# Sliding-window attention of layer 1: queries and keys packed over 128 partitions, and the score products, their PSUM placement and their readout rearranged to match

A Trainium2 kernel in raw Bass, reviewed for correctness before it was run.

## The reference

~~~python
import math
import jax, jax.numpy as jnp
from jax import lax
import numpy as np
D_MODEL = 1024
BATCH = 1
SEQ = 512
DEPTH = 2
CHUNK = 64
N_MIXERS = 2
N_SSD_LAYERS = (DEPTH + 1) // 2
N_SWA_LAYERS = DEPTH // 2
EPS = 1e-6
D_FF = 4 * D_MODEL
SSD_HEAD_DIM = 64
SSD_INNER = (3 * D_MODEL) // 2
SSD_HEADS = SSD_INNER // SSD_HEAD_DIM
SSD_GROUPS = 4
SSD_STATE = 128
SSD_CONV = 4
SSD_GN = SSD_GROUPS * SSD_STATE
SSD_CONV_DIM = SSD_INNER + 2 * SSD_GN
SSD_IN = SSD_INNER + SSD_CONV_DIM + SSD_HEADS
SWA_HEAD_DIM = 64
SWA_Q_HEADS = D_MODEL // SWA_HEAD_DIM
SWA_KV_HEADS = 4
SWA_WINDOW = 128
SWA_WINDOW_CHUNKS = SWA_WINDOW // CHUNK
SWA_Q_WIDTH = SWA_Q_HEADS * SWA_HEAD_DIM
SWA_KV_WIDTH = SWA_KV_HEADS * SWA_HEAD_DIM
SWA_IN = SWA_Q_WIDTH + 2 * SWA_KV_WIDTH
MEM_TOKENS = 256
MEM_HEADS = 4
MEM_HEAD_DIM = 128
MEM_WIDTH = MEM_HEADS * MEM_HEAD_DIM
REL_BUCKETS = 32
REL_MAX_DIST = 128
kernel_name = "hybrid_ssd_swa_sink_memxattn_trunk"
def rmsnorm(x, g):
    xf = x.astype(jnp.float32)
    y = xf * lax.rsqrt(jnp.mean(xf * xf, axis=-1, keepdims=True) + EPS)
    return (y * g.astype(jnp.float32)).astype(x.dtype)
def causal_depthwise_conv(x, w, b):
    k = w.shape[0]
    c = x.shape[-1]
    y = lax.conv_general_dilated(x, w[:, None, :].astype(x.dtype), window_strides=(1,),
                                 padding=[(k - 1, 0)],
                                 dimension_numbers=("NWC", "WIO", "NWC"),
                                 feature_group_count=c)
    return y + b.astype(x.dtype)
def ssd_chunked_scan(xh, dt, A, Bm, Cm):
    b, s = xh.shape[:2]
    nc = s // CHUNK
    r = SSD_HEADS // SSD_GROUPS
    f32 = jnp.float32
    X = (xh.astype(f32) * dt[..., None]).reshape(b, nc, CHUNK, SSD_GROUPS, r, SSD_HEAD_DIM)
    dA = (dt * A).reshape(b, nc, CHUNK, SSD_GROUPS, r)
    Bc = Bm.astype(f32).reshape(b, nc, CHUNK, SSD_GROUPS, SSD_STATE)
    Cc = Cm.astype(f32).reshape(b, nc, CHUNK, SSD_GROUPS, SSD_STATE)
    cs = jnp.cumsum(dA, axis=2)
    causal = jnp.tril(jnp.ones((CHUNK, CHUNK), dtype=bool))[None, None, :, :, None, None]
    seg = cs[:, :, :, None] - cs[:, :, None, :]
    Lmat = jnp.exp(jnp.where(causal, seg, -jnp.inf))
    CB = jnp.einsum("bclgn,bcsgn->bclsg", Cc, Bc)
    y_diag = jnp.einsum("bclsgr,bcsgrp->bclgrp", CB[..., None] * Lmat, X)
    decay_states = jnp.exp(cs[:, :, -1:] - cs)
    states = jnp.einsum("bclgn,bclgrp->bcgrpn", Bc, X * decay_states[..., None])
    chunk_decay = jnp.exp(cs[:, :, -1])
    def step(h, inp):
        dec, st = inp
        return dec[..., None, None] * h + st, h
    h0 = jnp.zeros((b, SSD_GROUPS, r, SSD_HEAD_DIM, SSD_STATE), f32)
    _, prev = lax.scan(step, h0, (jnp.moveaxis(chunk_decay, 1, 0), jnp.moveaxis(states, 1, 0)))
    prev = jnp.moveaxis(prev, 0, 1)
    y_off = jnp.einsum("bclgn,bcgrpn->bclgrp", Cc, prev) * jnp.exp(cs)[..., None]
    return (y_diag + y_off).reshape(b, s, SSD_HEADS, SSD_HEAD_DIM)
def ssd_mixer(zxbcdt, conv_w, conv_b, dt_bias, A_log, D_skip, gate_norm):
    b, s = zxbcdt.shape[:2]
    z = zxbcdt[..., :SSD_INNER]
    xBC = zxbcdt[..., SSD_INNER:SSD_INNER + SSD_CONV_DIM]
    dt_raw = zxbcdt[..., SSD_INNER + SSD_CONV_DIM:]
    xBC = jax.nn.silu(causal_depthwise_conv(xBC, conv_w, conv_b))
    xh = xBC[..., :SSD_INNER].reshape(b, s, SSD_HEADS, SSD_HEAD_DIM)
    Bm = xBC[..., SSD_INNER:SSD_INNER + SSD_GN].reshape(b, s, SSD_GROUPS, SSD_STATE)
    Cm = xBC[..., SSD_INNER + SSD_GN:].reshape(b, s, SSD_GROUPS, SSD_STATE)
    dt = jax.nn.softplus((dt_raw + dt_bias).astype(jnp.float32))
    A = -jnp.exp(A_log.astype(jnp.float32))
    y = ssd_chunked_scan(xh, dt, A, Bm, Cm)
    y = y + D_skip.astype(jnp.float32)[:, None] * xh.astype(jnp.float32)
    y = y.reshape(b, s, SSD_INNER) * jax.nn.silu(z.astype(jnp.float32))
    yg = y.reshape(b, s, SSD_GROUPS, SSD_INNER // SSD_GROUPS)
    yg = yg * lax.rsqrt(jnp.mean(yg * yg, axis=-1, keepdims=True) + EPS)
    y = yg.reshape(b, s, SSD_INNER) * gate_norm.astype(jnp.float32)
    return y.astype(zxbcdt.dtype)
def t5_bucket(rel):
    nb = REL_BUCKETS // 2
    max_exact = nb // 2
    base = jnp.where(rel > 0, nb, 0)
    n = jnp.abs(rel)
    large = max_exact + (jnp.log(jnp.maximum(n, 1).astype(jnp.float32) / max_exact)
                         / math.log(REL_MAX_DIST / max_exact) * (nb - max_exact)).astype(jnp.int32)
    large = jnp.minimum(large, nb - 1)
    return base + jnp.where(n < max_exact, n, large)
def swa_sink_attention(q, k, v, sinks, rel_bias):
    b, s = q.shape[:2]
    nc = s // CHUNK
    g = SWA_Q_HEADS // SWA_KV_HEADS
    band = SWA_WINDOW_CHUNKS * CHUNK
    pad = band - CHUNK
    qb = q.reshape(b, nc, CHUNK, SWA_KV_HEADS, g, SWA_HEAD_DIM)
    kp = jnp.pad(k, ((0, 0), (pad, 0), (0, 0), (0, 0)))
    vp = jnp.pad(v, ((0, 0), (pad, 0), (0, 0), (0, 0)))
    kb = jnp.concatenate([kp[:, w * CHUNK:w * CHUNK + s].reshape(b, nc, CHUNK, SWA_KV_HEADS, SWA_HEAD_DIM)
                          for w in range(SWA_WINDOW_CHUNKS)], axis=2)
    vb = jnp.concatenate([vp[:, w * CHUNK:w * CHUNK + s].reshape(b, nc, CHUNK, SWA_KV_HEADS, SWA_HEAD_DIM)
                          for w in range(SWA_WINDOW_CHUNKS)], axis=2)
    scores = jnp.einsum("bcqkgd,bcjkd->bkgcqj", qb, kb,
                        preferred_element_type=jnp.float32) * (SWA_HEAD_DIM ** -0.5)
    qi = jnp.arange(CHUNK)[:, None]
    kj = jnp.arange(band)[None, :]
    bucket = t5_bucket((kj - pad) - qi)
    bias = jnp.transpose(rel_bias.astype(jnp.float32)[bucket], (2, 0, 1))
    scores = scores + bias.reshape(SWA_KV_HEADS, g, CHUNK, band)[None, :, :, None]
    key_pos = jnp.arange(nc)[:, None] * CHUNK - pad + jnp.arange(band)[None, :]
    valid = (key_pos >= 0)[None, None, None, :, None, :]
    scores = jnp.where(valid, scores, -jnp.inf)
    sink = sinks.astype(jnp.float32).reshape(1, SWA_KV_HEADS, g, 1, 1, 1)
    m = jnp.maximum(jnp.max(scores, axis=-1, keepdims=True), sink)
    p = jnp.exp(scores - m)
    denom = jnp.sum(p, axis=-1, keepdims=True) + jnp.exp(sink - m)
    p = (p / denom).astype(v.dtype)
    out = jnp.einsum("bkgcqj,bcjkd->bcqkgd", p, vb)
    return out.reshape(b, s, SWA_Q_WIDTH)
def memory_cross_attention(q_flat, mem_kv):
    b, s = q_flat.shape[:2]
    q = q_flat.reshape(b, s, MEM_HEADS, MEM_HEAD_DIM)
    mk = mem_kv[..., :MEM_WIDTH].reshape(b, -1, MEM_HEADS, MEM_HEAD_DIM)
    mv = mem_kv[..., MEM_WIDTH:].reshape(b, -1, MEM_HEADS, MEM_HEAD_DIM)
    sc = jnp.einsum("bshd,bmhd->bhsm", q, mk, preferred_element_type=jnp.float32) * (MEM_HEAD_DIM ** -0.5)
    p = jax.nn.softmax(sc, axis=-1).astype(mv.dtype)
    return jnp.einsum("bhsm,bmhd->bshd", p, mv).reshape(b, s, MEM_WIDTH)
def squared_relu_mlp(u, w_up, w_down):
    return jnp.square(jax.nn.relu(u @ w_up)) @ w_down
def setup_inputs(seed: int = 0) -> dict:
    key = jax.random.key(seed)
    ks = jax.random.split(key, 32)
    f32 = jnp.float32
    def nrm(k, shape, scale):
        return jax.random.normal(k, shape, f32) * scale
    def gain(k, shape):
        return 1.0 + 0.02 * jax.random.normal(k, shape, f32)
    dt0 = jnp.exp(jax.random.uniform(ks[5], (N_SSD_LAYERS, SSD_HEADS), f32,
                                     math.log(1e-3), math.log(1e-1)))
    return {
        "x": nrm(ks[0], (BATCH, SEQ, D_MODEL), 1.0),
        "mem": nrm(ks[1], (BATCH, MEM_TOKENS, D_MODEL), 1.0),
        "ssd_w_in": nrm(ks[2], (N_SSD_LAYERS, D_MODEL, SSD_IN + MEM_WIDTH), D_MODEL ** -0.5),
        "ssd_conv_w": nrm(ks[3], (N_SSD_LAYERS, SSD_CONV, SSD_CONV_DIM), SSD_CONV ** -0.5),
        "ssd_conv_b": nrm(ks[4], (N_SSD_LAYERS, SSD_CONV_DIM), 0.02),
        "ssd_dt_bias": dt0 + jnp.log(-jnp.expm1(-dt0)),
        "ssd_A_log": jnp.log(jax.random.uniform(ks[6], (N_SSD_LAYERS, SSD_HEADS), f32, 1.0, 16.0)),
        "ssd_D": gain(ks[7], (N_SSD_LAYERS, SSD_HEADS)),
        "ssd_gate_norm": gain(ks[8], (N_SSD_LAYERS, SSD_INNER)),
        "ssd_w_out": nrm(ks[9], (N_SSD_LAYERS, SSD_INNER + MEM_WIDTH, D_MODEL), (SSD_INNER + MEM_WIDTH) ** -0.5),
        "swa_w_in": nrm(ks[10], (N_SWA_LAYERS, D_MODEL, SWA_IN + MEM_WIDTH), D_MODEL ** -0.5),
        "swa_sinks": nrm(ks[11], (N_SWA_LAYERS, SWA_Q_HEADS), 0.5),
        "swa_w_out": nrm(ks[12], (N_SWA_LAYERS, SWA_Q_WIDTH + MEM_WIDTH, D_MODEL), (SWA_Q_WIDTH + MEM_WIDTH) ** -0.5),
        "rel_bias": nrm(ks[13], (REL_BUCKETS, SWA_Q_HEADS), 0.5),
        "mem_norm": gain(ks[14], (DEPTH, D_MODEL)),
        "w_mem_kv": nrm(ks[15], (DEPTH, D_MODEL, 2 * MEM_WIDTH), D_MODEL ** -0.5),
        "norm_mix_pre": gain(ks[16], (DEPTH, D_MODEL)),
        "norm_mix_post": gain(ks[17], (DEPTH, D_MODEL)),
        "norm_mlp_pre": gain(ks[18], (DEPTH, D_MODEL)),
        "norm_mlp_post": gain(ks[19], (DEPTH, D_MODEL)),
        "w_up": nrm(ks[20], (DEPTH, D_MODEL, D_FF), D_MODEL ** -0.5),
        "w_down": nrm(ks[21], (DEPTH, D_FF, D_MODEL), D_FF ** -0.5),
    }
def reference(x, mem, ssd_w_in, ssd_conv_w, ssd_conv_b, ssd_dt_bias, ssd_A_log, ssd_D,
              ssd_gate_norm, ssd_w_out, swa_w_in, swa_sinks, swa_w_out, rel_bias,
              mem_norm, w_mem_kv, norm_mix_pre, norm_mix_post, norm_mlp_pre, norm_mlp_post,
              w_up, w_down):
    b, s = x.shape[:2]
    h = x
    for i in range(DEPTH):
        j = i // N_MIXERS
        mem_kv = rmsnorm(mem, mem_norm[i]) @ w_mem_kv[i]
        u = rmsnorm(h, norm_mix_pre[i])
        if i % N_MIXERS == 0:
            proj = u @ ssd_w_in[j]
            y_mix = ssd_mixer(proj[..., :SSD_IN], ssd_conv_w[j], ssd_conv_b[j], ssd_dt_bias[j],
                              ssd_A_log[j], ssd_D[j], ssd_gate_norm[j])
            y_mem = memory_cross_attention(proj[..., SSD_IN:], mem_kv)
            w_out = ssd_w_out[j]
        else:
            proj = u @ swa_w_in[j]
            q = proj[..., :SWA_Q_WIDTH].reshape(b, s, SWA_Q_HEADS, SWA_HEAD_DIM)
            k = proj[..., SWA_Q_WIDTH:SWA_Q_WIDTH + SWA_KV_WIDTH].reshape(b, s, SWA_KV_HEADS, SWA_HEAD_DIM)
            v = proj[..., SWA_Q_WIDTH + SWA_KV_WIDTH:SWA_IN].reshape(b, s, SWA_KV_HEADS, SWA_HEAD_DIM)
            y_mix = swa_sink_attention(q, k, v, swa_sinks[j], rel_bias)
            y_mem = memory_cross_attention(proj[..., SWA_IN:], mem_kv)
            w_out = swa_w_out[j]
        mixed = jnp.concatenate([y_mix, y_mem], axis=-1) @ w_out
        h = h + rmsnorm(mixed, norm_mix_post[i])
        f = squared_relu_mlp(rmsnorm(h, norm_mlp_pre[i]), w_up[i], w_down[i])
        h = h + rmsnorm(f, norm_mlp_post[i])
    return h
_drawn_inputs = setup_inputs
def setup_inputs(seed=0):
    import zlib
    import numpy as np
    out = dict(_drawn_inputs(seed))
    spreads = {}
    factors = {'ssd_D': 30.753,
     'ssd_gate_norm': 3.814,
     'swa_sinks': 26.293,
     'mem_norm': 8.0,
     'norm_mix_post': 3.111,
     'norm_mlp_pre': 3.383,
     'norm_mlp_post': 3.557,
     'rel_bias': 8.0}
    for name, (base, spread) in spreads.items():
        noise = np.random.default_rng([zlib.crc32(name.encode()), seed]).standard_normal(out[name].shape)
        drawn = base * np.exp(spread * noise) if base else spread * noise
        out[name] = __import__('jax').numpy.asarray(drawn.astype(out[name].dtype))
    for name, factor in factors.items():
        out[name] = (out[name] * factor).astype(out[name].dtype)
    return out
~~~

## The kernel before

This version passed the check below.

Parts that the change does not touch are left out, as marked.

~~~python
import math
from contextlib import ExitStack
import numpy as np
import concourse.bass as bass
from concourse import mybir
F32 = mybir.dt.float32
F32R = mybir.dt.float32r
ALU = mybir.AluOpType
ACT = mybir.ActivationFunctionType
AX = mybir.AxisListType
P = 128
T, D, FF, M = 512, 1024, 4096, 256
KT, NT, MT = D // P, T // P, M // P
EPS = 1e-6
HD, SH, SG, SR = 64, 24, 4, 6
SI = SH * HD
XBC = SI + 2 * SG * P
TAPS = 4
C_DT, C_QM0 = SI + XBC, SI + XBC + SH
QH, KVH, CH = 16, 4, 64
NCH = T // CH
MH = 4
NBUCKET, REL = 32, 192
LOOK = 3
WARM = 20
B_GRP = (0, 3, 5, 7)
B_C = 1
B_Z = (2, 4, 6)
G_Z = 3
B_Q0, N_Q0 = 8, 8
B_MEM, N_MEM = 9, 9
B_W0, N_W0 = 13, 13
B_F0, N_F0 = 17, 15
B_KV, N_KV = 33, 27
B_QA, N_QA = 34, 28
B_QB, N_QB = 35, 29
# ... lines 37 to 39 left out
N_PANELS = 4 * (B_F1 + 16)
ARENA = 211968
U_AT = 93
POOL = 83456
R_RAW, R_ABS, R_E, R_1E, R_LN, R_E1, R_T, R_Q, R_DT, R_DA, R_CS, R_AFT, R_TOT, R_A = range(14)
R_SUM, R_AFTDT = R_E, R_1E
U_MEM = [8, 16]
U0 = [None, 0, 24, 32, 40]
UNITS = NT * SG
UNIT_START = (10, 12, 14, 17, 20, 22, 25, 28, 30, 33, 36, 38, 41, 44, 46, 49)
UNIT_AT = {p: v for v, p in enumerate(UNIT_START)}
CONV_IN = {1: 0, 2: 1, 4: 2, 6: 3, 8: 4}
MEM_AT = {29 + 11 * i + r: (i, r) for i in range(2) for r in range(4)}
Y0_SLOT = {(44 + f, 0): f for f in range(9)} | {(53, 2): 9, (54, 0): 10, (54, 1): 11}
MA_STEP = {(53, 1): 0, (54, 0): 1, (54, 3): 2, (55, 2): 3, (56, 1): 4, (57, 0): 5, (57, 2): 6, (58, 0): 7}
# ... lines 55 to 66 left out
W_FIRST = {1: 0, 2: 1}
W_TURN = {6 + 2 * u: u for u in range(2 * NCH)}
W_LAST = 38
Q_OUT = {14: 0, 16: 1}
QM_OUT = {30: 0, 32: 1}
M_FIRST = (38, 39)
M_TURN = {41 + n: n for n in range(2 * MH)}
M_LAST = 50
# ... lines 75 to 81 left out
def build(nc, a, out):
    ctx = ExitStack()
    with ctx:
        def sem(name):
            return ctx.enter_context(nc.semaphore(name))
        base = (nc.sbuf_base + 31) // 32 * 32
        ctx.enter_context(nc.sbuf_tensor("arena", [P, ARENA // 4], F32))
# ... lines 89 to 151 left out
        csT = put("csT", [NT * SH, P], F32, 91.5)
        csrow = [put(f"csrow{i}", [P, SR, P], F32, 63 + 3 * i) for i in range(3)]
        xtok = [put(f"xtok{i}", [P, 512], F32, 72 + 2 * i) for i in range(2)]
        Kseg = put("Kseg", [P, SR, P], F32, 76)
        DI = put("DI", [P, SR, P], F32, 79)
        CBm = put("CBm", [P, P], F32, 82)
        Xdec = [put(f"Xdec{i}", [P, SR, HD], F32, 82.5 + 1.5 * i) for i in range(2)]
        yoff = put("yoff", [P, SR * HD], F32, 85.5)
        yacc = put("yacc", [P, SR * HD], F32, 87)
        ysq = put("ysq", [P, SR * HD], F32, 88.5)
        state = put("state", [P, SR, HD], F32, 90)
        mp0 = [put(f"mp0{i}", [P, 2, M], F32, U_AT + 24 + 2 * i) for i in range(2)]
        mpT0 = [put(f"mpT0{i}", [P, MT, T], F32, U_AT + 4 * i) for i in range(2)]
        ymhi0 = put("ymhi0", [P, MH, T], F32R, 72)
        ymlo0 = put("ymlo0", [P, MH, T], F32R, 80)
        Y0_AT = (56, 40, 44, 32, 36, 48, 52, 24, 28, 60, 64, 68)
        y0hi = [put(f"y0hi{f}", [P, T], F32R, at0) for f, at0 in enumerate(Y0_AT)]
        y0lo = [put(f"y0lo{f}", [P, T], F32R, at0 + 2) for f, at0 in enumerate(Y0_AT)]
        o0 = put("o0", [P, NT, 512], F32, 0)
        g_post = put("g_post", [P, D], F32, 8)
        g_pre = put("g_pre", [P, D], F32, 12)
        sq = [put(f"sq{i}", [P, T], F32, 16 + 2 * i) for i in range(2)]
        junk = put("junk", [P, D], F32, 16)
        og = [put(f"og{i}", [P, 512], F32, 20 + 2 * i) for i in range(2)]
        u_tok = put("u_tok", [P, D], F32, 88)
        hidhi = put("hidhi", [P, 4, 4, T], F32R, 24)
        hidlo = put("hidlo", [P, 4, 4, T], F32R, 56)
        kT = put("kT", [CH, KVH, T], F32, 0)
        V = put("V", [P, NT, KVH * CH], F32, 8)
        V2 = put("V2", [P, NT, KVH * CH], F32, 12)
        qmT1 = put("qmT1", [P, MH, T], F32, 16)
        y1hi = put("y1hi", [P, 8, T], F32R, 24)
        y1lo = put("y1lo", [P, 8, T], F32R, 40)
        qT = put("qT", [CH, QH // 2, NCH, 2, CH], F32, 56)
        mp1 = [put(f"mp1{i}", [P, 2, M], F32, 108 + 2 * i) for i in range(2)]
        ymhi1 = put("ymhi1", [P, MH, T], F32R, 56)
        ymlo1 = put("ymlo1", [P, MH, T], F32R, 64)
        pT = [nc.alloc_sbuf_tensor_at(f"pT{i}", [P, 4, 2, CH], F32, offset=kv_at + 8192 + 2048 * i)
              for i in range(2)]
        mpT1 = [put(f"mpT1{i}", [P, MT, T], F32, 116 + 4 * i) for i in range(2)]
        bias = nc.alloc_sbuf_tensor_at("bias", [P, 8, P], F32, offset=kv_at)
        satt = nc.alloc_sbuf_tensor_at("satt", [P, 6, 64], F32, offset=small_at)
        sc = [nc.alloc_sbuf_tensor_at("sc0", [P, 4, P], F32, offset=small_at + 2048),
              put("sc1", [P, 4, P], F32, 90)]
        g_mem, g_mix_pre = ([par[:, 16 * j + 8 * i:16 * j + 8 * i + 8] for i in range(2)] for j in range(2))
        g_gate = par[:, 32:44]
        conv_w = par[:, 92:172].rearrange("p (w c) -> p w c", w=TAPS)
        conv_b = par[:, 172:192]
        def channels(o):
            return [16, 17, 18, 19] if o == 1 else [3 * max(o - 1, 0) + x for x in range(3)] + [12 + max(o - 1, 0)]
        G = [ctx.enter_context(nc.psum_tensor(f"G{i}", [P, 512], F32)) for i in range(4)]
        X = [ctx.enter_context(nc.psum_tensor(f"X{i}", [P, 512], F32)) for i in range(4)]
        BM = [X[0], X[2], X[1], X[3]]
        U_BANK = [(G[0], G[1]), (G[2], G[3]), (G[0], G[1]), (X[2], X[3])]
        N_F = (N_F0, N_F1)
        N_OUT = (N_W0, N_F0 + 10, N_W1, N_F1 + 10)
        F_DOWN = (F_W0, F_F0 + 9, F_W1, F_F1 + 9)
        E_OUT = (4 * B_W0 + 8, 4 * B_F0 + 56, 4 * B_W1 + 6, 4 * B_F1 + 56)
        E_NORM = (4 * B_W0 + 16, 4 * B_F0 + 64, 4 * B_W1 + 12, 4 * B_F1 + 64)
        raw_in = [sem(f"raw_in{i}") for i in range(2)]
        raw_b_in = [sem(f"raw_b_in{i}") for i in range(2)]
# ... lines 213 to 259 left out
        skew = nc.dram_tensor("bias_rows", (QH, CH * REL), F32, kind="Internal").ap()
        cs_rows = nc.dram_tensor("cs_rows", (UNITS, SR * P), F32, kind="Internal").ap()
# ... lines 262 to 268 left out
        def _(sp):
            def load(src, blk, q):
                if not (isinstance(blk, int) and 4 * blk + q < 2):
                    sp.wait_ge(lo_done, 4 * blk + q - 1)
                sp.dma_start(raw[q % 2][:, :, :], src).then_inc(raw_in[q % 2], 16)
            def view(w, c0, groups):
                return w[:, c0:c0 + 512 * groups].rearrange("(q k p) (j n) -> q j p k n", k=2, p=P, n=512)
            def cols(c0, n):
                return a["ssd_w_in"][0][:, c0:c0 + n].rearrange("(q k p) n -> q p k n", k=2, p=P)
            def load_group(g, q):
# ... lines 279 to 361 left out
            for n in range(12):
                load(v[n % 6, n // 6], B_W1 + n // 4, n % 4)
                if n == 7:
                    sp.wait_ge(a_o, 2 * NCH)
                    gains("norm_mix_post", "norm_mlp_pre", 1, 1)
            mlp(1, B_F1)
# ... lines 368 to 425 left out
        def _(act):
# ... lines 427 to 438 left out
            def ahead(blk, qs=range(4)):
                for q in qs:
                    hi(blk + (q + LOOK) // 4, (q + LOOK) % 4)
            def token_rms(t, src, junk):
                act.activation(junk, src, ACT.Square, accum_out=tok_rms[:, 0, t:t + 1]).then_inc(tok_sq, 1)
                act.wait_ge(tok_sq, t + 1)
                act.activation(tok_rms[:, 1, t:t + 1], tok_rms[:, 0, t:t + 1], ACT.Sqrt, bias=eps[:, 0:1],
# ... lines 446 to 520 left out
            def conv_out(o, n):
                for b, ch in enumerate(channels(o)):
# ... lines 523 to 526 left out
                    act.activation(conv[b][:, :], G[b][:, :], ACT.Identity, scale=conv_w[:, TAPS - 1, ch:ch + 1],
                                   bias=conv_b[:, ch:ch + 1]).then_inc(bank_free[b], 1)
            def conv_tanh(o, b0):
                if b0 == 2:
# ... lines 531 to 564 left out
            def first_steps(blk, q):
# ... lines 566 to 593 left out
                elif (blk, q) == (2, 0):
                    act.wait_ge(rel_mm, 1)
                    act.activation(rel_t[:, :], X[3][0:QH, 256:256 + REL], ACT.Copy).then_inc(rel_sb, 1)
                elif (blk, q) == (4, 2):
                    act.wait_ge(rel_sb, 1)
                    act.dma_start(skew.rearrange("h (q r) -> h q r", r=REL),
                                  rel_t[:, :].unsqueeze(1).to_broadcast([QH, CH, REL])).then_inc(rel_out, 16)
                    act.dma_start(sink_row[:, :], a["swa_sinks"].to_broadcast([P, QH])).then_inc(sink_in, 16)
            def panel(p, next_panel=None):
                v = UNIT_AT.get(p - 3)
# ... lines 604 to 629 left out
            for blk in range(B_W0):
# ... lines 631 to 642 left out
                elif blk == B_Q0:
                    act.wait_ge(xbc_done, 20)
                    for b in range(4):
                        group_ready(act, N_Q0, 4 * B_Q0 + 4, b)
                        act.activation(qmT0[:, b, :], G[b][:, :], ACT.Copy,
                                       scale=float(P) ** -0.5).then_inc(bank_free[b], 1)
            def mixer_out_panel(q):
                todo = (B_W0 + q // 4, (q % 4,))
# ... lines 651 to 669 left out
            def bias_rows():
# ... lines 671 to 673 left out
                for s in range(2):
                    act.dma_start(bias[CH * s:CH * s + CH, :, :], rowsv[s][:, :, 0:P]).then_inc(bias_in, 16)
            def first_squares(m, src):
                for t in range(NT):
                    if m % 2 == 0:
# ... lines 679 to 794 left out
                act.wait_ge(panel_done, 4 * B_KV + 4)
                act.activation(V[:, 2 + t, :], X[1][:, 256 * t:256 * t + 256], ACT.Copy).then_inc(half_v, 1)
            for b in (2, 3):
                act.wait_ge(bank_free[b], F_KV + 1)
            act.wait_ge(half_v, 2)
            act.dma_start(V2[0:CH, 1:NT, :], V[CH:P, 0:NT - 1, :]).then_inc(v2_done, 16)
            act.dma_start(V2[CH:P, 1:NT, :], V[0:CH, 1:NT, :]).then_inc(v2_done, 16)
            def w_exp(u):
                w = P if u % NCH else CH
                act.wait_ge(a_neg, u + 1)
                act.activation(satt[:, 2, 4 * u:4 * u + 4], satt[:, 4, 4 * u:4 * u + 4], ACT.Exp).then_inc(a_exp, 1)
                for r in range(4):
                    act.activation(sc[u % 2][:, r, 0:w], sc[u % 2][:, r, 0:w], ACT.Exp,
                                   bias=satt[:, 1, 4 * u + r:4 * u + r + 1],
                                   accum_out=satt[:, 3, 4 * u + r:4 * u + r + 1]).then_inc(a_exp, 1)
            def w_out(u):
                hf, c = divmod(u, NCH)
                act.wait_ge(a_o, u + 1)
                act.activation(y1hi[:, 4 * hf:4 * hf + 4, CH * c:CH * c + CH],
                               X[3][:, 0:256].rearrange("p (r q) -> p r q", r=4), ACT.Copy).then_inc(a_hi, 1)
            def w_turned(u):
                w = P if u % NCH else CH
                act.wait_ge(a_tr, u + 1)
                act.activation(pT[u % 2][0:w, :, :, :],
                               X[2][0:w, :].rearrange("p (r s q) -> p r s q", r=4, s=2), ACT.Copy).then_inc(a_pT, 1)
            def queries(n, blk, j, b):
                group_ready(act, n, 4 * blk + 4, b)
                for s in range(2):
                    half = slice(CH * s, CH * s + CH)
                    cp = act.activation(qT[:, 4 * j + b, :, s, :],
                                        G[b][half, :].rearrange("p (c q) -> p c q", q=CH), ACT.Copy)
                cp.then_inc(bank_free[b], 1)
            def memory_queries(b):
                group_ready(act, N_Q1, 4 * B_Q1 + 4, b)
                act.activation(qmT1[:, b, :], G[b][:, :], ACT.Copy,
                               scale=float(P) ** -0.5).then_inc(bank_free[b], 1)
            def attention_panel(blk, q):
                todo = (blk, (q,))
                first = 4 * (4 * blk + q - SLOT0)
                if first == 0:
                    ahead(*todo)
                    todo = None
                for slot in range(first, first + 4):
                    if W_FIRST.get(slot) == 0:
                        w_exp(0)
                    u = W_TURN.get(slot)
                    if u is not None:
                        if u + 1 < 2 * NCH:
                            w_exp(u + 1)
                        if todo is not None:
                            ahead(*todo)
                            todo = None
                        if u >= 1:
                            w_out(u - 1)
                        w_turned(u)
                    if slot == W_LAST:
                        w_out(2 * NCH - 1)
# ... lines 852 to 877 left out
        def _(dve):
# ... lines 879 to 889 left out
            def ahead(blk, qs=range(4)):
                for q in qs:
                    lo(blk + (q + LOOK) // 4, (q + LOOK) % 4)
            def token_norm(t, src, dst):
                dve.wait_ge(tok_root, t + 1)
                link(dve.reciprocal(tok_rms[:, 2, t:t + 1], tok_rms[:, 1, t:t + 1]))
                dve.tensor_scalar(dst, src, tok_rms[:, 2, t:t + 1], None, ALU.mult).then_inc(tok_norm, 1)
            def u0_lo(k):
                dve.wait_ge(uhi_ready, k + 1)
# ... lines 899 to 980 left out
            def z_out(j):
                n = B_Z[j]
                for b in range(4):
                    dve.wait_ge(z_tanh, 4 * j + b + 1)
                    dve.scalar_tensor_tensor(out=sz[:, b, j, :], in0=tanh[b % 2][:, :], scalar=1.0,
                                             in1=G[b][:, :], op0=ALU.add, op1=ALU.mult).then_inc(bank_free[b], 1)
            def convolve_pair(o, b0, n):
                for b in (b0, b0 + 1):
                    dve.wait_ge(bank_free[b], n + 1)
                for x, w in enumerate((2, 1, 0)):
                    for b in (b0, b0 + 1):
# ... lines 992 to 995 left out
                        dve.scalar_tensor_tensor(out=c, in0=xconv[o][:, b, 0:T - (TAPS - 1 - w)],
                                                 scalar=conv_w[:, w, ch:ch + 1], in1=c, op0=ALU.mult,
                                                 op1=ALU.add).then_inc(conv_ready if w == 0 else conv_step, 1)
            def silu_pair(o, b0):
                for b in (b0, b0 + 1):
                    dve.wait_ge(x_tanh, 4 * o + b + 1)
                    dve.scalar_tensor_tensor(out=xconv[o][:, b, :], in0=tanh[b % 2][:, :], scalar=1.0,
                                             in1=conv[b][:, :], op0=ALU.add, op1=ALU.mult).then_inc(xbc_done, 1)
            def unit_masked(v):
                if v >= 1:
# ... lines 1006 to 1023 left out
            def unit_state(v):
# ... lines 1025 to 1033 left out
                else:
                    dve.wait_ge(s_decayed, decs(v))
                    dve.tensor_tensor(state[:, :, :], new, state[:, :, :], ALU.add).then_inc(s_state, 1)
            def unit_gate(v):
                g, c = divmod(v, NT)
# ... lines 1039 to 1127 left out
            def first_bias(m):
                dve.wait_ge(ss0_done, 4 * m + 4)
                dve.tensor_scalar(stat[:, 1, 4 * m:4 * m + 4], stat[:, 0, 4 * m:4 * m + 4], 1.0 / D, EPS,
                                  ALU.mult, ALU.add).then_inc(bias0_done, 1)
            def gained(m, t):
                c = 4 * m + t
# ... lines 1134 to 1137 left out
            def add_out(m, t):
# ... lines 1139 to 1147 left out
                dve.scalar_tensor_tensor(out=h[:, t, 0:512], in0=o0[:, t, :], scalar=stat[:, 4, c:c + 1],
                                         in1=h[:, t, 0:512], op0=ALU.mult, op1=ALU.add).then_inc(h_half, 1)
                dve.wait_ge(og1_done, c + 1)
                dve.scalar_tensor_tensor(out=h[:, t, 512:1024], in0=og[t % 2][:, :], scalar=stat[:, 4, c:c + 1],
                                         in1=h[:, t, 512:1024], op0=ALU.mult, op1=ALU.add).then_inc(h_done, 1)
            def scaled(m, t):
                c = 4 * m + t
# ... lines 1155 to 1202 left out
            def mlp(i, f0, blk):
                def half_relu(b, src):
                    return dve.tensor_scalar(og[b % 2][:, 0:256], src, 0.0, None, ALU.max)
                def half_hid_lo(x, b):
# ... lines 1207 to 1240 left out
                    hid_lo(3)
                m = 2 * i + 1
                for f in range(2):
                    with dve.Fori(1 - f, 4) as j:
                        up(f, j)
                    n, b0 = N_F[i] + 6 * f + 4, blk + 8 * f + 4
                    ahead(b0)
                    ahead(b0 + 1)
                    if f == 0:
                        ahead(b0 + 2)
                        ahead(b0 + 3)
                    else:
                        for t in range(NT):
                            group_ready(dve, n, 4 * b0 + 8, t)
                            dve.wait_ge(bank_free[t], f0 + 5)
                            dve.tensor_tensor(o0[:, t, :], G[t][:, :], o0[:, t, :], ALU.add).then_inc(bank_free[t], 1)
                        dve.wait_ge(g_post_in, 16 * (m + 1))
                        for t in range(NT):
                            dve.wait_ge(ss0_done, 4 * m + t + 1)
                            dve.tensor_tensor(o0[:, t, :], o0[:, t, :], g_post[:, 0:512], ALU.mult).then_inc(og_done, 1)
                        first_bias(m)
                        ahead(b0 + 2)
                        ahead(b0 + 3, (0,))
            out_proj(B_W0, 8, 0, B_F0)
            mlp(0, F_F0, B_F0)
            boundary(1, B_KV)
            def keys(x, b, src, sem_):
                for s in range(2):
                    half = slice(CH * s, CH * s + CH)
                    tt = dve.tensor_copy(kT[:, 2 * b + s, 256 * x:256 * x + 256], src[half, 256 * b:256 * b + 256])
                tt.then_inc(sem_, 1)
            for b in range(2):
                dve.wait_ge(half_ready, 4 + 2)
                keys(0, b, G[2], bank_free[b])
            ahead(B_KV, (1, 2, 3))
            for b in range(2):
                dve.wait_ge(out_ready, 3 * N_KV + 2)
                keys(1, b, X[0], half_k)
            def queries(n, blk, j, b):
                group_ready(dve, n, 4 * blk + 4, b)
                for s in range(2):
                    half = slice(CH * s, CH * s + CH)
                    tt = dve.tensor_copy(qT[:, 4 * j + b, :, s, :],
                                         G[b][half, :].rearrange("p (c q) -> p c q", q=CH))
                tt.then_inc(bank_free[b], 1)
            ahead(B_QA)
            for b in (0, 2):
                queries(N_QA, B_QA, 0, b)
            dve.wait_ge(sink_in, 16)
            for s in range(2):
                half = slice(CH * s, CH * s + CH)
                link(dve.tensor_copy(sinkb[half, 0, :], sink_row[half, :].rearrange("p (r s) -> p r s", s=2)[:, :, s]))
            link(dve.tensor_scalar(sinkb[:, 1, :], sinkb[:, 0, :], -1.0, None, ALU.mult))
            dve.wait_ge(bias_in, 32)
            def w_scores(u):
                hf, c = divmod(u, NCH)
                w = P if c > 0 else CH
                cols, heads = slice(4 * u, 4 * u + 4), slice(4 * hf, 4 * hf + 4)
                dve.wait_ge(a_s, u + 1)
                if u >= 2:
                    dve.wait_ge(a_tr, u - 1)
                s = X[u % 2][:, :].rearrange("p (r n) -> p r n", r=4)
                dve.scalar_tensor_tensor(out=sc[u % 2][:, :, 0:w], in0=s[:, :, 0:w], scalar=float(CH) ** -0.5,
                                         in1=bias[:, heads, P - w:P], op0=ALU.mult, op1=ALU.add).then_inc(a_sb, 1)
                dve.wait_ge(a_sb, u + 1)
                link(dve.tensor_reduce(satt[:, 0, cols], sc[u % 2][:, :, 0:w], AX.X, ALU.max))
                link(dve.scalar_tensor_tensor(out=satt[:, 1, cols], in0=satt[:, 0, cols], scalar=-1.0,
                                              in1=sinkb[:, 1, heads], op0=ALU.mult, op1=ALU.min))
                dve.tensor_tensor(satt[:, 4, cols], satt[:, 1, cols], sinkb[:, 0, heads], ALU.add).then_inc(a_neg, 1)
            def w_norm(u):
                w = P if u % NCH else CH
                cols = slice(4 * u, 4 * u + 4)
                dve.wait_ge(a_exp, 5 * u + 5)
                link(dve.tensor_tensor(satt[:, 5, cols], satt[:, 2, cols], satt[:, 3, cols], ALU.add))
                link(dve.reciprocal(satt[:, 5, cols], satt[:, 5, cols]))
                dve.tensor_tensor(sc[u % 2][:, :, 0:w], sc[u % 2][:, :, 0:w],
                                  satt[:, 5, cols].unsqueeze(2).to_broadcast([P, 4, w]), ALU.mult).then_inc(a_p, 1)
            def w_lo(u):
                hf, c = divmod(u, NCH)
                where = (slice(None), slice(4 * hf, 4 * hf + 4), slice(CH * c, CH * c + CH))
                dve.wait_ge(a_hi, u + 1)
                dve.tensor_tensor(y1lo[where], X[3][:, 0:256].rearrange("p (r q) -> p r q", r=4),
                                  y1hi[where].bitcast(F32), ALU.subtract).then_inc(a_lo, 1)
            def attention_panel(blk, q):
                todo = (blk, (q,))
                first = 4 * (4 * blk + q - SLOT0)
                if first == 0:
                    ahead(*todo)
                    todo = None
                for slot in range(first, first + 4):
                    if W_FIRST.get(slot) == 0:
# ... lines 1332 to 1366 left out
        def _(pe):
            def gemm(n, blk, panels, form, x_wait, free, q0=0, total=None, after_bank=None, go_on=False):
                total = total or panels
                for q in range(panels):
# ... lines 1371 to 1374 left out
                    for b in range(4):
# ... lines 1376 to 1383 left out
                        if b == 3:
                            mm.then_inc(panel_done, 1)
                        elif q == total - 1:
                            mm.then_inc(out_ready, 1)
                        if after_bank is not None:
                            after_bank(q, b)
            def bank(f):
                return lambda b: pe.wait_ge(bank_free[b], f)
            def last_panels(n, blk, total, form, x_wait, q0, after):
                for t in range(NT):
                    for x, q in enumerate(range(total - 4, total)):
# ... lines 1395 to 1403 left out
                        if t == NT - 1:
                            mm.then_inc(panel_done, 1)
                        elif x == 3:
                            mm.then_inc(out_ready, 1)
                        after(t, x)
            def turn_u(m, t, f):
# ... lines 1410 to 1431 left out
            def split(m, n, blk, form, f):
                for half in range(2):
                    for q in range(4):
                        if half == 0:
                            pe.wait_ge(lo_done, 4 * blk + q + 1)
                        if q == 0:
                            pe.wait_ge(ulo_ready, U0[m + 2] + 4 * half + 4)
                            if half == 1:
                                pe.wait_ge(og1_done, 4 * m + 2)
                        for b in range(4):
# ... lines 1442 to 1445 left out
                            if half == 0 and q == 3:
                                mm.then_inc(half_ready, 1)
                            elif half == 1 and b == 3:
                                mm.then_inc(panel_done, 1)
                            elif half == 1 and q == 3:
                                mm.then_inc(out_ready, 1)
                            if half == 0 and (q, b) == (2, 0):
                                turn_u(m, 2, f)
                            elif half == 0 and (q, b) == (3, 0):
                                turn_u(m, 3, f)
            def half_bank(half, b):
                return (G[2 + b // 2] if half == 0 else X[b // 2])[:, 256 * (b % 2):256 * (b % 2) + 256]
            def half_still(half, b, s, k, kt):
                o = half_bank(half, b)
                cols, toks = slice(P * b, P * b + P), slice(256 * half, 256 * half + 256)
                return [(o, whi[s][:, k, cols], uhi[:, kt, toks], b % 2 == 0),
                        (o, whi[s][:, k, cols], ulo[:, kt, toks], False),
                        (o, wlo[s][:, k, cols], uhi[:, kt, toks], False)]
            def half_keys_values(half, b, s, k, kt):
                if b < 2:
                    return half_still(half, b, s, k, kt)
# ... lines 1467 to 1502 left out
            def u_of(kt):
                return uhi[:, kt, :], ulo[:, kt, :]
            def u_wait(c0):
                return lambda kt: pe.wait_ge(ulo_ready, c0 + kt + 1)
            pe.wait_ge(consts, 1)
            for x in range(WARM):
# ... lines 1509 to 1522 left out
            def memory_scores(i, q, B, n):
# ... lines 1524 to 1526 left out
                for t in range(2):
                    rows = slice(P * (2 * tp + t), P * (2 * tp + t) + P)
                    mm = pe.matmul(B[tp][:, M * t:M * t + M], q[:, h, rows], memKT[i][:, h, :],
                                   start=True, stop=True)
                mm.then_inc(ma_s, 1)
            def memory_values(i, mpT, B, h):
                pe.wait_ge(ma_pT, 8 * i + 2 * h + 2)
                if 4 * i + h >= 1:
                    pe.wait_ge(ma_lo, 4 * i + h)
                for mt in range(MT):
                    mm = pe.matmul(B[3][:, :], memV[i][:, mt, P * h:P * h + P], mpT[h % 2][:, mt, :],
                                   start=(mt == 0), stop=(mt == MT - 1))
                mm.then_inc(ma_o, 1)
            def memory_step(i, mp, mpT, q, B, n):
                h, tp = divmod(n, 2)
# ... lines 1542 to 1564 left out
            def within(v):
# ... lines 1566 to 1573 left out
                pe.matmul(X[2][:, 384:512], xgrp[g][:, 3, chunk], xC[:, g, chunk],
                          start=True, stop=True).then_inc(s_cb, 1)
            def from_state(v):
                g, c = divmod(v, NT)
# ... lines 1578 to 1581 left out
                pe.matmul(X[0][:, 0:384], xC[:, g, P * c:P * c + P],
                          state[:, :, :].rearrange("p h d -> p (h d)"), start=True, stop=True).then_inc(s_off, 1)
            def to_state(v):
                if v % NT == NT - 1:
# ... lines 1586 to 1588 left out
                pe.matmul(X[2][:, 0:384], xtok[v % 2][:, 384:512],
                          Xdec[sts(v) % 2][:, :, :].rearrange("p h d -> p (h d)"),
                          start=True, stop=True).then_inc(s_st, 1)
            def outputs(v):
                pe.wait_ge(s_m, v + 1)
                if v >= 1:
                    pe.wait_ge(s_gated, v)
                for h in range(SR):
                    mm = pe.matmul(X[1][:, HD * h:HD * h + HD], csrow[v % 3][:, h, :], xtok[v % 2][:, HD * h:HD * h + HD],
                                   start=True, stop=True)
                mm.then_inc(s_y, 1)
            def y0_tile(f):
                pe.wait_ge(gate_done, 4 * (f // 3) + 4)
# ... lines 1602 to 1619 left out
            def first_steps(p, b):
                if (p, b) == (3, 1):
                    pe.wait_ge(rel_in, 32)
                    pe.wait_ge(ulo_ready, KT)
                    pe.matmul(X[3][0:QH, 256:256 + REL], rb[:, :], onehot[:, :],
                              start=True, stop=True).then_inc(rel_mm, 1)
                elif (p, b) == (3, 3):
                    pe.wait_ge(dtlo_done, 1)
                    for k in range(KT):
                        for x, (st, mv) in enumerate(((dthi, uhi), (dthi, ulo), (dtlo, uhi))):
                            mm = pe.matmul(X[1][0:SH, :], st[:, k, :], mv[:, k, :],
                                           start=(k == 0 and x == 0), stop=(k == KT - 1 and x == 2))
                    mm.then_inc(dt_mm, 1)
                elif (p, b) == (4, 1):
                    pe.wait_ge(dt_copied, 1)
# ... lines 1635 to 1638 left out
                elif (p, b) == (5, 3):
                    pe.wait_ge(consts, 4)
                    pe.wait_ge(dt_dve, 12)
                    for x, st in enumerate((upper, after, ones)):
                        pe.matmul(X[1][:, NT * SH * x:NT * SH * (x + 1)], st[:, :], small[:, R_DA, :],
                                  start=True, stop=True).then_inc(cs_mm, 1)
                elif (p, b) == (6, 3):
                    pe.wait_ge(cs_raw, 1)
# ... lines 1647 to 1724 left out
            def mlp(i, f0, blk):
# ... lines 1726 to 1728 left out
                for f in range(2):
                    def hid_wait(kt):
                        pe.wait_ge(hid_done, 32 * i + 16 * f + max(kt + 1, 4))
                    with pe.Fori(1 - f, 4) as j:
                        gemm(N_F[i] + 6 * f + j, blk + 8 * f + j, 4, weights_still(u_of), u_wait(U0[2 * i + 2]),
                             bank(f0 + 5 * f + j))
                    n, b0 = N_F[i] + 6 * f + 4, blk + 8 * f + 4
                    gemm(n, b0, 8, tokens_still(hid_of, G), hid_wait, bank(f0 + 5 * f + 4))
                    if f == 0:
                        pe.wait_ge(half_free, 4 * i + 4)
                        pe.wait_ge(ulo_ready, U0[2 * i + 2] + 8)
                        gemm(n + 1, b0 + 2, 8, tokens_still(hid_of, X), hid_wait, lambda b: None)
                    else:
                        gemm(n + 1, b0 + 2, 4, tokens_still(hid_of, X), hid_wait, lambda b: None, total=8, go_on=True)
                        last_panels(n + 1, b0 + 2, 8, tokens_still(hid_of, X), hid_wait, 0,
                                    turn_behind(2 * i + 1, f0 + 10))
            mlp(0, F_F0, B_F0)
            split(1, N_KV, B_KV, half_keys_values, F_KV)
            gemm(N_QA, B_QA, 4, weights_still(u_of), u_wait(U0[3]), bank(F_QA))
            def w_scores(u):
                hf, c = divmod(u, NCH)
                if u % NCH == 0:
                    for x in range(4):
                        pe.wait_ge(bank_free[x], F_QA + hf + 1)
                if u >= 2:
                    pe.wait_ge(a_sb, u - 1)
                w = P if c > 0 else CH
                for r in range(4):
                    kv = (4 * hf + r) // 2
                    st = qT[:, 4 * hf + r, c, :, :].rearrange("p s q -> p (s q)")
                    mm = pe.matmul(X[u % 2][:, P * r:P * r + w], st, kT[:, kv, CH * c + CH - w:CH * c + CH],
                                   start=True, stop=True)
                mm.then_inc(a_s, 1)
            def w_values(u):
                hf, c = divmod(u, NCH)
                w = P if c > 0 else CH
                pe.wait_ge(a_pT, u + 1)
                if u >= 1:
                    pe.wait_ge(a_lo, u)
                if u == 2:
                    pe.wait_ge(v2_done, 32)
                vals = V if c % 2 or c == 0 else V2
                for g in range(2):
                    kv = 2 * hf + g
                    for s in range(2):
                        mm = pe.matmul(X[3][CH * s:CH * s + CH, P * g:P * g + P],
                                       vals[0:w, c // 2, CH * kv:CH * kv + CH],
                                       pT[u % 2][0:w, 2 * g:2 * g + 2, s, :], start=True, stop=True)
                mm.then_inc(a_o, 1)
            def w_transposes(u):
                w = P if u % NCH else CH
                pe.wait_ge(a_p, u + 1)
                if u >= 1:
                    pe.wait_ge(a_pT, u)
                for r in range(4):
                    tr = pe.transpose(X[2][0:w, P * r:P * r + P], sc[u % 2][:, r, 0:w], ident[:, :])
                tr.then_inc(a_tr, 1)
            def attention_behind(blk):
                def after_bank(q, b):
# ... lines 1788 to 1803 left out
                    if slot == M_FIRST[0]:
                        for x in range(4):
                            pe.wait_ge(bank_free[x], F_Q1 + 1)
                        pe.wait_ge(a_sb, 2 * NCH)
                        memory_scores(1, qmT1, X, 0)
                    elif slot == M_FIRST[1]:
                        memory_scores(1, qmT1, X, 1)
                    n = M_TURN.get(slot)
                    if n is not None:
                        if n == 0:
                            pe.wait_ge(a_pT, 2 * NCH)
                        if n == 2:
                            pe.wait_ge(a_lo, 2 * NCH)
                        memory_step(1, mp1, mpT1, qmT1, X, n)
                    if slot == M_LAST:
# ... lines 1819 to 1826 left out
            def y1_wait(kt):
                if kt < 8:
                    pe.wait_ge(a_lo, NCH * (1 + kt // 4))
                else:
                    pe.wait_ge(ma_lo, 4 + kt - 8 + 1)
# ... lines 1832 to 1839 left out
_INS = ["x", "mem", "ssd_w_in", "ssd_conv_w", "ssd_conv_b", "ssd_dt_bias", "ssd_A_log", "ssd_D",
        "ssd_gate_norm", "ssd_w_out", "swa_w_in", "swa_sinks", "swa_w_out", "rel_bias", "mem_norm",
        "w_mem_kv", "norm_mix_pre", "norm_mix_post", "norm_mlp_pre", "norm_mlp_post", "w_up", "w_down"]
def kernel(**inputs):
# ... lines 1844 to 1849 left out
    aps = {name: nc.dram_tensor(f"in_{name}", v.shape, mybir.dt.from_np(v.dtype), kind="ExternalInput").ap()
           for name, v in given.items()}
    out = nc.dram_tensor("out", (1, T, D), F32, kind="ExternalOutput").ap()
# ... lines 1853 to 1856 left out
~~~

## The change

The change stores keys and queries of the windowed attention on all 128 partitions, with even key/value heads on partitions 0–63 and odd ones on 64–127. Both tensors take half the SBUF bytes per partition, and the key copy becomes one instruction per bank half. The 64-deep score products alternate between the two row halves of the PE array, so neighbouring matmuls can overlap. Each row half has its own PSUM bank, `X[g]`, and successive units alternate between the two 256-column halves of both banks.

~~~diff
--- before.py
+++ after.py
@@ -175,15 +175,15 @@
         og = [put(f"og{i}", [P, 512], F32, 20 + 2 * i) for i in range(2)]
         u_tok = put("u_tok", [P, D], F32, 88)
         hidhi = put("hidhi", [P, 4, 4, T], F32R, 24)
         hidlo = put("hidlo", [P, 4, 4, T], F32R, 56)
-        kT = put("kT", [CH, KVH, T], F32, 0)
+        kT = put("kT", [P, KVH // 2, T], F32, 0)
         V = put("V", [P, NT, KVH * CH], F32, 8)
         V2 = put("V2", [P, NT, KVH * CH], F32, 12)
         qmT1 = put("qmT1", [P, MH, T], F32, 16)
         y1hi = put("y1hi", [P, 8, T], F32R, 24)
         y1lo = put("y1lo", [P, 8, T], F32R, 40)
-        qT = put("qT", [CH, QH // 2, NCH, 2, CH], F32, 56)
+        qT = put("qT", [P, QH // 4, NCH, 2, CH], F32, 56)
         mp1 = [put(f"mp1{i}", [P, 2, M], F32, 108 + 2 * i) for i in range(2)]
         ymhi1 = put("ymhi1", [P, MH, T], F32R, 56)
         ymlo1 = put("ymlo1", [P, MH, T], F32R, 64)
         pT = [nc.alloc_sbuf_tensor_at(f"pT{i}", [P, 4, 2, CH], F32, offset=kv_at + 8192 + 2048 * i)
@@ -818,11 +818,12 @@
                 act.activation(pT[u % 2][0:w, :, :, :],
                                X[2][0:w, :].rearrange("p (r s q) -> p r s q", r=4, s=2), ACT.Copy).then_inc(a_pT, 1)
             def queries(n, blk, j, b):
                 group_ready(act, n, 4 * blk + 4, b)
+                kv = slice(CH * (b // 2), CH * (b // 2) + CH)
                 for s in range(2):
                     half = slice(CH * s, CH * s + CH)
-                    cp = act.activation(qT[:, 4 * j + b, :, s, :],
+                    cp = act.activation(qT[kv, 2 * j + b % 2, :, s, :],
                                         G[b][half, :].rearrange("p (c q) -> p c q", q=CH), ACT.Copy)
                 cp.then_inc(bank_free[b], 1)
             def memory_queries(b):
                 group_ready(act, N_Q1, 4 * B_Q1 + 4, b)
@@ -1264,12 +1265,9 @@
             out_proj(B_W0, 8, 0, B_F0)
             mlp(0, F_F0, B_F0)
             boundary(1, B_KV)
             def keys(x, b, src, sem_):
-                for s in range(2):
-                    half = slice(CH * s, CH * s + CH)
-                    tt = dve.tensor_copy(kT[:, 2 * b + s, 256 * x:256 * x + 256], src[half, 256 * b:256 * b + 256])
-                tt.then_inc(sem_, 1)
+                dve.tensor_copy(kT[:, b, 256 * x:256 * x + 256], src[:, 256 * b:256 * b + 256]).then_inc(sem_, 1)
             for b in range(2):
                 dve.wait_ge(half_ready, 4 + 2)
                 keys(0, b, G[2], bank_free[b])
             ahead(B_KV, (1, 2, 3))
@@ -1277,11 +1275,12 @@
                 dve.wait_ge(out_ready, 3 * N_KV + 2)
                 keys(1, b, X[0], half_k)
             def queries(n, blk, j, b):
                 group_ready(dve, n, 4 * blk + 4, b)
+                kv = slice(CH * (b // 2), CH * (b // 2) + CH)
                 for s in range(2):
                     half = slice(CH * s, CH * s + CH)
-                    tt = dve.tensor_copy(qT[:, 4 * j + b, :, s, :],
+                    tt = dve.tensor_copy(qT[kv, 2 * j + b % 2, :, s, :],
                                          G[b][half, :].rearrange("p (c q) -> p c q", q=CH))
                 tt.then_inc(bank_free[b], 1)
             ahead(B_QA)
             for b in (0, 2):
@@ -1298,11 +1297,15 @@
                 cols, heads = slice(4 * u, 4 * u + 4), slice(4 * hf, 4 * hf + 4)
                 dve.wait_ge(a_s, u + 1)
                 if u >= 2:
                     dve.wait_ge(a_tr, u - 1)
-                s = X[u % 2][:, :].rearrange("p (r n) -> p r n", r=4)
-                dve.scalar_tensor_tensor(out=sc[u % 2][:, :, 0:w], in0=s[:, :, 0:w], scalar=float(CH) ** -0.5,
-                                         in1=bias[:, heads, P - w:P], op0=ALU.mult, op1=ALU.add).then_inc(a_sb, 1)
+                for g in range(2):
+                    s = X[g][:, 256 * (u % 2):256 * (u % 2) + 256].rearrange("p (r n) -> p r n", r=2)
+                    biased = dve.scalar_tensor_tensor(out=sc[u % 2][:, 2 * g:2 * g + 2, 0:w], in0=s[:, :, 0:w],
+                                                      scalar=float(CH) ** -0.5,
+                                                      in1=bias[:, 4 * hf + 2 * g:4 * hf + 2 * g + 2, P - w:P],
+                                                      op0=ALU.mult, op1=ALU.add)
+                biased.then_inc(a_sb, 1)
                 dve.wait_ge(a_sb, u + 1)
                 link(dve.tensor_reduce(satt[:, 0, cols], sc[u % 2][:, :, 0:w], AX.X, ALU.max))
                 link(dve.scalar_tensor_tensor(out=satt[:, 1, cols], in0=satt[:, 0, cols], scalar=-1.0,
                                               in1=sinkb[:, 1, heads], op0=ALU.mult, op1=ALU.min))
@@ -1752,13 +1755,15 @@
                         pe.wait_ge(bank_free[x], F_QA + hf + 1)
                 if u >= 2:
                     pe.wait_ge(a_sb, u - 1)
                 w = P if c > 0 else CH
-                for r in range(4):
-                    kv = (4 * hf + r) // 2
-                    st = qT[:, 4 * hf + r, c, :, :].rearrange("p s q -> p (s q)")
-                    mm = pe.matmul(X[u % 2][:, P * r:P * r + w], st, kT[:, kv, CH * c + CH - w:CH * c + CH],
-                                   start=True, stop=True)
+                for r in range(2):
+                    for g in range(2):
+                        kv = slice(CH * g, CH * g + CH)
+                        c0 = 256 * (u % 2) + P * r
+                        st = qT[kv, 2 * hf + r, c, :, :].rearrange("p s q -> p (s q)")
+                        mm = pe.matmul(X[g][:, c0:c0 + w], st, kT[kv, hf, CH * c + CH - w:CH * c + CH],
+                                       start=True, stop=True)
                 mm.then_inc(a_s, 1)
             def w_values(u):
                 hf, c = divmod(u, NCH)
                 w = P if c > 0 else CH
~~~

## The check

The check is the build for the chip, then a run in the instruction-level simulator with its race detector on. The run must end, and the outputs must be finite and agree with the reference within bounds. The ways it can end:

A. it passes
B. a data race: two accesses to the same memory (SBUF, PSUM or DRAM) that nothing orders, a PSUM bank conflict among them
C. a semaphore race: a wait that different increments can meet, or an increment or clear that is not ordered with a wait and can change what the wait sees
D. deadlock or hang: instructions wait on each other for ever, whether the build finds the cycle, the simulator stops, or the run times out
E. NaN or inf turns up in an output or on the way
F. wrong values: finite, but they differ from the reference by more than the check allows
G. a read of memory that was never written or still holds another tile's data, or an access out of bounds
H. the build refuses the kernel: no space, an operand or instruction that the hardware rules do not allow, or a check of the builder such as low-precision accumulation
I. the chip stops the program with an error

## The review, before the run

**Head mapping.** Query tile `(j, b)` holds heads `2(4j+b)` and `2(4j+b)+1`, whose key/value head is `2j + b//2`. The new `qT[kv, 2 * j + b % 2, :, s, :]` puts the tile on partition half `b//2`. `kT[:, b, ...] = src[:, 256*b:...]` puts key head `2b+s` on half `s`, index `b`. In `w_scores`, `qT[kv, 2 * hf + r]` with `kT[kv, hf]` pairs tile `4hf+2g+r` with key head `2hf+g`. That is the old `(4*hf+r)//2`. DVE stores the result in `sc[:, 2*g:2*g+2]` with bias rows `4*hf+2*g`, so the order seen by `satt`, `sinkb` and the transposes is unchanged. Safe.

**Space and initialisation.** `kT` is now 4 KiB at 0 and `qT` 16 KiB at 56. Both `x` halves and both `b` of `kT` are written. All four `qT` indices are written on both partition halves. Safe.

**Aliases.** `ymhi1`/`ymlo1` (56–72) now cover the whole of `qT`. They are written from the memory outputs, which PE issues after its last score. `o0` and `hidlo` are finished before `keys` and `queries` write. The second query block writes indices 2 and 3 while PE reads 0 and 1. Safe.

**Operand rules.** Stationary and moving operands both start at partition 0 or 64. Half of the query copies from PSUM to SBUF shift partitions by 64, as half of the old ones did. Each DVE instruction has one PSUM input. The two row tiles write different banks, as the Trainium skill's PSUM page requires.

**First use of both banks.** `w_scores(0)` now touches X[1] as well as X[0]. It waits for all four `bank_free[x] >= F_QA + hf + 1`. ACT raises its share after reading V from X[1], and DVE raises its share after reading keys from X[0]. Ordered.

**Counts.** `a_s` and `a_sb` still rise once per unit, the latter on the second of the two DVE instructions. The reduction's `a_sb` wait therefore follows both. The memory scores wait for `a_sb >= 16` before reusing X[0] and X[1]. No deadlock appears.

**X[0] and X[1] between neighbouring units.** Before, unit u owned a whole bank, `X[u % 2]`. PE filled one bank while DVE read the other, and `if u >= 2: pe.wait_ge(a_sb, u - 1)` was the right guard for reuse two units later. Now every unit uses both banks and only the column half alternates. Each `X[i]` is `[P, 512]` F32, exactly one 2 KiB bank. The wait still protects only the bytes of unit u−2 and says nothing about unit u−1.

With numbers: `W_FIRST = {1: 0, 2: 1}` issues unit 0 after slot 1 and unit 1 after slot 2. Unit 0 writes columns 0:64 and 128:192 of X[0] and X[1], then raises `a_s` to 1. DVE, once past `a_s >= 1`, reads those columns. PE only has the intervening bank's projection matmuls to do before `w_scores(1)`. That call has no `a_sb` wait, because u < 2, and no `bank_free` wait, because `u % NCH` is 1. It writes columns 256:512 of the same two banks, on all 128 partitions. No shown wait orders this write after DVE's read of unit 0.

In later turns PE writes unit u+2 knowing only `a_sb >= u+1`. DVE may still be reading unit u+1, unless the `a_p` wait in `w_transposes` happens to cover it. That depends on parts not shown, but units 0 and 1 already suffice.

Disjoint columns do not help. The Trainium skill's PSUM page says a TensorE write and a VectorE read in the same bank and quadrant collide whatever the address. Elsewhere the kernel respects this: `keys` waits for both halves of a bank (`half_ready, 4 + 2`) before reading either.

**Numerics.** The products and their summation are unchanged. `start=True` in the other half clears bits, not data, and no accumulation is open.

Least trusted place: the `a_sb` wait in PE's `w_scores` together with the new `X[g]` column-half addressing. The remaining doubt is whether the checker tests whole banks or only bytes, and whether a hidden wait orders units 0 and 1.

Chances: A 0.19, B 0.73, C 0.01, D 0.01, E 0.01, F 0.02, G 0.01, H 0.02, I 0.00

Forecast: B

## The result

The version failed with a data race.

~~~text
PsumBankConflict: PSUM bank conflict (core 0): DVE READ(X0) and the earlier PE WRITE(X0) both use PSUM bank 4, partitions 0-31, and nothing orders them: the earlier instruction is PE instruction #3968 and engine DVE is only synchronized with PE instructions through #3959. Two engines may not access one 2048-byte PSUM bank within the same 32-partition quadrant at the same time, reads included and whether or not their bytes overlap (here partitions 0-127 on PE and 0-127 on DVE): the bank is one single-ported RAM per partition and the hardware does not arbitrate. On trn2 the NEFF runs to completion and NRT reports TRAINIUM_NC_ERROR_TYPE_PSUM_COLLISION (NRT_EXEC_COMPLETED_WITH_ERR, code 1004), a colliding read can return corrupted data and a colliding Activation or DVE write is mostly dropped; measured for every pairing of a PE write, an Activation read or write and a DVE read or write in one block, clean across quadrants and across banks. Order the two with a semaphore wait, or put them on different banks. (neuron-cc's scheduler fences such pairs, in a pass concourse does not run; Tile serializes the accesses to each PSUM bank.)
Prior Instruction I-9748 :  PE Matmult out=[dt.float32@X0_set+384:[[512, 128], [1, 128]]] in=[dt.float32@kT_166_set:[[1024, 64], [1, 128]], dt.float32@qT_172_set+1152:[[4096, 64], [1, 128]]] start_tensor_calc=True stop_tensor_calc=True tile_size=(64, 128) tile_position=(0, 0) 
Current Instruction I-4644 : DVE TensorScalarPtr wait:S[a_s]>=1 out=[dt.float32@sc0_183_set:[[512, 128], [128, 2], [1, 64]]] in=[dt.float32@X0_set:[[512, 128], [128, 2], [1, 64]], 0.125, dt.float32@bias_181_set+64:[[1024, 128], [128, 2], [1, 64]]] op0=AluOpType.mult reverse0=False op1=AluOpType.add reverse1=False apply_transpose=False is_tensor_scalar_addr=False is_scalar_tensor_tensor=True is_tensor_tensor_scan=False negate_second_output=False 
Prior Instruction Traceback:
  File
~~~

## The repair

A later version passed the same check. Against the failing version:

~~~diff
--- before.py
+++ after.py
@@ -1293,19 +1293,19 @@
             dve.wait_ge(bias_in, 32)
             def w_scores(u):
                 hf, c = divmod(u, NCH)
                 w = P if c > 0 else CH
                 cols, heads = slice(4 * u, 4 * u + 4), slice(4 * hf, 4 * hf + 4)
                 dve.wait_ge(a_s, u + 1)
                 if u >= 2:
                     dve.wait_ge(a_tr, u - 1)
                 for g in range(2):
-                    s = X[g][:, 256 * (u % 2):256 * (u % 2) + 256].rearrange("p (r n) -> p r n", r=2)
+                    s = X[g][:, 0:256].rearrange("p (r n) -> p r n", r=2)
                     biased = dve.scalar_tensor_tensor(out=sc[u % 2][:, 2 * g:2 * g + 2, 0:w], in0=s[:, :, 0:w],
                                                       scalar=float(CH) ** -0.5,
                                                       in1=bias[:, 4 * hf + 2 * g:4 * hf + 2 * g + 2, P - w:P],
                                                       op0=ALU.mult, op1=ALU.add)
                 biased.then_inc(a_sb, 1)
                 dve.wait_ge(a_sb, u + 1)
                 link(dve.tensor_reduce(satt[:, 0, cols], sc[u % 2][:, :, 0:w], AX.X, ALU.max))
                 link(dve.scalar_tensor_tensor(out=satt[:, 1, cols], in0=satt[:, 0, cols], scalar=-1.0,
                                               in1=sinkb[:, 1, heads], op0=ALU.mult, op1=ALU.min))
@@ -1747,27 +1747,26 @@
                                     turn_behind(2 * i + 1, f0 + 10))
             mlp(0, F_F0, B_F0)
             split(1, N_KV, B_KV, half_keys_values, F_KV)
             gemm(N_QA, B_QA, 4, weights_still(u_of), u_wait(U0[3]), bank(F_QA))
             def w_scores(u):
                 hf, c = divmod(u, NCH)
                 if u % NCH == 0:
                     for x in range(4):
                         pe.wait_ge(bank_free[x], F_QA + hf + 1)
-                if u >= 2:
-                    pe.wait_ge(a_sb, u - 1)
+                if u >= 1:
+                    pe.wait_ge(a_sb, u)
                 w = P if c > 0 else CH
                 for r in range(2):
                     for g in range(2):
                         kv = slice(CH * g, CH * g + CH)
-                        c0 = 256 * (u % 2) + P * r
                         st = qT[kv, 2 * hf + r, c, :, :].rearrange("p s q -> p (s q)")
-                        mm = pe.matmul(X[g][:, c0:c0 + w], st, kT[kv, hf, CH * c + CH - w:CH * c + CH],
+                        mm = pe.matmul(X[g][:, P * r:P * r + w], st, kT[kv, hf, CH * c + CH - w:CH * c + CH],
                                        start=True, stop=True)
                 mm.then_inc(a_s, 1)
             def w_values(u):
                 hf, c = divmod(u, NCH)
                 w = P if c > 0 else CH
                 pe.wait_ge(a_pT, u + 1)
                 if u >= 1:
                     pe.wait_ge(a_lo, u)
                 if u == 2:
~~~

## Which parts matter

Each of these was run through the same check:

- only the part of the repair at lines 1302 to 1302 (from `s = X[g][:, 256 * (u % 2):256 * (u % 2) + 256].rearrange("p (r n) -> p`) of the failing version: failed with a data race, as before
- only the part of the repair at lines 1756 to 1757 (from `if u >= 2:`) of the failing version: passed the check
- only the part of the repair at lines 1762 to 1764 (from `c0 = 256 * (u % 2) + P * r`) of the failing version: failed with a data race, as before

## Why

**The fault.** The change moved each unit's scores from one whole bank, `X[u % 2]`, to a column half of two banks: `c0 = 256 * (u % 2) + P * r` and `mm = pe.matmul(X[g][:, c0:c0 + w], ...)`. It left PE's guard as it was: `if u >= 2:` / `pe.wait_ge(a_sb, u - 1)`. That wait shows that DVE has read unit u−2.

The old layout needed no more, because unit u−1 lay in the other bank. In the new layout unit u−1 lies in the same two banks, at other columns. Each `X[i]` is 512 F32 wide, which is one 2 KiB bank. The rule is per bank and quadrant, so separate columns give no protection.

**The message, decoded.**

- The PE write goes to `X0_set+384`. That is 256·1 + 128·1, so u is odd and r = 1.
- `qT_172_set+1152` is 1024 + 128, so the tile index is 1 and c is 1. With `2 * hf + r` equal to 1 and r = 1, hf is 0. `tile_position=(0, 0)` gives g = 0. This is unit 1, r = 1, g = 0.
- The DVE instruction has `wait:S[a_s]>=1`, reads `X0_set` at width 64, writes `sc0` and takes the bias at offset 64, which is `P - w`. This is unit 0, g = 0.

**The order of events.** PE issues unit 0, whose last matmul raises `a_s` to 1. DVE's `w_scores(0)` waits for no more than that before it reads columns 0:64 and 128:192 of X[0]. PE goes on to unit 1. There it meets no `a_sb` wait, since u < 2, and no `bank_free` wait, since `u % NCH` is 1. It writes columns 256:512 of the same bank. In the simulated run that write came before DVE's read. DVE was "only synchronized with PE instructions through #3959", and the write is #3968. The gap fits unit 0 ending at #3959, but the instructions between are not all printed, so that count is not proved.

**What removes it.** The runs of parts decide. Replacing the wait alone, by `if u >= 1:` / `pe.wait_ge(a_sb, u)`, passed. Either column change alone failed with a data race.

The new wait is a cure. `a_sb` rises on the second of DVE's two score instructions for a unit, so `a_sb >= u` means that both X[0] and X[1] have been read for unit u−1 before PE writes unit u. In the other direction, DVE's `dve.wait_ge(a_s, u + 1)` holds its read until PE has issued the unit's last matmul and it has finished. The two engines then take strict turns on these banks.

**What has nothing to do with it.** The moves to `X[g][:, 0:256]` and `P * r` only drop the alternating column half. Once the turns are strict that half buys nothing. These two edits belong together: with one alone, PE and DVE disagree on the columns of odd units. Both together without the wait were not run; by the code, unit 1 would then overwrite bytes that DVE may still be reading.

**Not settled.** The evidence does not show whether later units raced too, since `w_transposes` waits on `a_p` and the order of the calls within a slot is not all printed. It also does not show what the lost overlap between PE and DVE costs in time.

## On a chip

It would do harm if the two accesses overlapped in time: the Trainium skill's PSUM page reports, from measurement, that a TensorE write with a VectorE read in one bank and quadrant raises `PSUM_COLLISION` (status 1004), even at disjoint columns, and that the colliding read mostly returns wrong data. Nothing shown tells how often the two would overlap on a chip with this code's timing.

## The review in hindsight

The review was right, and named the very pair that the tool reported: DVE's read of unit 0 against PE's write of unit 1. The deciding step was to ask what the unchanged wait still proved under the new layout: "The wait still protects only the bytes of unit u−2 and says nothing about unit u−1." It then closed the ways out for u = 1 one by one, with no `a_sb` wait because u < 2 and no `bank_free` wait because `u % NCH` is 1. It also refused the excuse of disjoint columns.

It kept two doubts open: whether the checker works by bank or by byte, and whether a hidden wait orders units 0 and 1. The tool message settles both. The conflict holds "whether or not their bytes overlap", and nothing ordered the two instructions. The place it trusted least, PE's `a_sb` wait together with the new column-half addressing, holds the one part of the repair that passed alone. No real flaw shows.

## What to carry to other kernels

When a double buffer moves from two PSUM banks to two halves of one bank, work out the reuse waits again: a wait that covers the use two steps back must now cover the one just before. Between TensorE and VectorE the unit of protection is the bank and 32-partition quadrant, so disjoint columns do not separate a write from a read. Try the first two trips with numbers, because guards of the form `if u >= 2` leave exactly those trips without that wait.
